# A new load plan, visit order and PSUM evacuation plan for the Strassen-style weight-gradient kernel: 20 paired loads, merged input transfers, a per-visit Scalar share and an explicit order for the final additions

A Trainium2 kernel in Tile, reviewed for correctness before it was run.

## The reference

~~~python
import numpy as np
def setup_inputs():
    batch, m, k, n = 16, 512, 1024, 768
    return {
        "input": np.random.randn(batch, m, k).astype(np.float32),
        "grad_output": np.random.randn(batch, m, n).astype(np.float32),
    }
def reference(input: np.ndarray, grad_output: np.ndarray) -> np.ndarray:
    grad_weight = np.einsum('bmk,bmn->kn', input, grad_output)
    return grad_weight.astype(np.float32)
import numpy as _np_drawn
_drawn = setup_inputs
def setup_inputs():
    _np_drawn.random.seed(62786533)
    return _drawn()
~~~

## The kernel before

This version passed the check below.

~~~python
from contextlib import ExitStack
import concourse.bass as bass
import concourse.tile as tile
from concourse import bass_utils, mybir
from concourse._compat import with_exitstack
P = 128
LOADS = "sssPssssPsPsPPPPPPPPPPPPPPPsssss"
ORDER = (
    "A1 C1!0,0,0,0 D1 D2!0,0,0,0 A2 B1 B2 B3!0,0,0,0 A3 C4!0,0,0,0 A4 A5 B4 B5 B6!0,0,0,0 A6 "
    "C6!0,0,0,0 D6 6A7 D8!0,0,0,0 A8 o1!0,0,0,0 A9 B8!0,0,0,0 A10 C9 C10!0,0,0,0 A11 "
    "q1!0,0,0,0 A12 D12 A13 D13 A14!0,0,0,0 D14!0,0,0,0 n1 C14!0,0,0,0 B13 B14 6n2!0,0,0,0 "
    "B15 p1 p2!0,0,0,0 B16!0,0,0,0 m1 m2 A17!0,0,1,1 D18 4m3!0,0,0,0 D19 D20 B18!0,0,0,0 "
    "C18!0,0,1,1 A21 D21 4A22!0,0,0,0 D22 o4!2,0,1,1 q4 2D23!3,0,0,0 q5 n5 3n6!0,0,0,0 q6 p5 "
    "p6!6,0,0,0 q7 o7!1,0,0,2 m7 3q8!1,0,0,0 m8 A25 A26!5,0,0,0 m9 p9!1,0,0,2 D27 "
    "3m10!1,0,0,0 D28 n10!3,0,0,2 D29 A29!2,0,1,1 o11 2o12!2,0,0,0 D30 q12 4D31!1,0,0,0 q13 "
    "p12 p13!5,0,0,0 q14 m14!2,1,0,1 n14!2,0,0,2 q15 o15 4q16!0,0,0,0 o16 D34!2,0,1,1 "
    "A34!1,1,0,3 o17 n17 3o18!0,0,0,0 n18!0,0,0,0 A35 m18!0,0,0,0 A39 q18!0,0,0,0 p18!0,0,0,0 "
    "A41 A43 C22 C24 C26 A46!13,0,0,0 B23 B24 B28!6,0,0,0 C28!5,0,0,0 D46!0,0,0,0 "
).split()
WARMUP = [512] * 10 + [128] * 2
PAIRS_HELD = 14
SUMS_HELD = 9
CARRIED = (2, 3)
COPIED = CARRIED or (1, 3)
@with_exitstack
def kernel_body(
    ctx: ExitStack,
    tc: tile.TileContext,
    input: bass.AP,
    grad_output: bass.AP,
    out: bass.AP,
):
    nc = tc.nc
    bf16 = mybir.dt.bfloat16
    f32 = mybir.dt.float32
    B, M, K = input.shape
    _, _, N = grad_output.shape
    S = B * M // P
    KH = K // 2
    NH = N // 2
    Q = KH // P
    X = input.rearrange("b m k -> (b m) k")
    G = grad_output.rearrange("b m n -> (b m) n")
    OUT = out.rearrange("(ks p) n -> p ks n", p=P)
    head = ctx.enter_context(tc.tile_pool(name="head", bufs=1))
    pairs = ctx.enter_context(tc.tile_pool(name="pairs", bufs=PAIRS_HELD))
    sums = ctx.enter_context(tc.tile_pool(name="sums", bufs=SUMS_HELD))
    accp = ctx.enter_context(tc.tile_pool(name="accp", bufs=1))
    psum = ctx.enter_context(tc.tile_pool(name="psum", bufs=1, space=bass.MemoryType.PSUM))
    acc = accp.tile([P, 2 * Q, N], f32, name="acc")
    macc = accp.tile([P, 5, Q, NH], f32, name="macc")
    SLOT = {"n": 0, "p": 1, "m": 2, "o": 3, "q": 4}
    E = mybir.EngineType
    ctx.enter_context(tc.manual_schedule(engines={E.PE, E.DVE, E.Activation}))
    xf = [pairs.tile([P, K], f32, name=f"xf{s}", tag="xp") for s in range(2)]
    gf = pairs.tile([P, N], f32, name="gf", tag="gp")
    nc.sync.dma_start(out=gf[:, 0:NH], in_=G[0:P, 0:NH])
    nc.scalar.dma_start(out=xf[0], in_=X[0:P, :])
    nc.sync.dma_start(out=gf[:, NH:N], in_=G[0:P, NH:N])
    nc.scalar.dma_start(out=xf[1], in_=X[P : 2 * P, :])
    ones = nc.const_aps.tensor(1.0, (P, P), bf16)
    wps = psum.tile([P, 512], f32, name="bank7")
    for cols in WARMUP:
        nc.tensor.matmul(
            wps[:, 0:cols],
            ones,
            nc.const_aps.tensor(1.0, (P, cols), bf16),
            start=True,
            stop=True,
        )
    items = []
    xg = []
    for u, kind in enumerate(LOADS):
        pool = pairs if u else head
        xp = pool.tile([P, 2, K], bf16, name="xp", tag="xp")
        gp = pool.tile([P, 2, N], bf16, name="gp", tag="gp")
        for h in range(2):
            s = 2 * u + h
            if s > 0:
                nc.gpsimd.dma_start(out=gp[:, h, :], in_=G[s * P : (s + 1) * P, :])
            if s > 1:
                nc.gpsimd.dma_start(out=xp[:, h, :], in_=X[s * P : (s + 1) * P, :])
            if kind == "s":
                items.append(("s", xp[:, h, :], gp[:, h, :]))
        if kind == "P":
            items.append(("P", xp, gp))
        xg.append((xp, gp))
    opened = {}
    extra = {}
    def sum_g1(i):
        _, xp, gp = items[i]
        ge = sums.tile([P, 3, NH], bf16, name="ge")
        xe = sums.tile([P, 3, KH], bf16, name="xe")
        extra[i] = (xe, ge)
        g = gp.rearrange("p m (h n) -> p m h n", h=2)
        nc.vector.tensor_add(out=ge[:, 0:2, :], in0=g[:, :, 0, :], in1=g[:, :, 1, :])
    def sum_g2(i):
        _, xp, gp = items[i]
        nc.vector.tensor_add(out=extra[i][1][:, 2, :], in0=gp[:, 0, 0:NH], in1=gp[:, 1, NH:N])
    def sum_g3(i):
        _, xp, gp = items[i]
        g = gp.rearrange("p m (h n) -> p (m h) n", h=2)
        nc.vector.tensor_sub(out=g[:, 1:3, :], in0=g[:, 1:3, :], in1=g[:, 3::-3, :])
    def sum_x1(i):
        _, xp, gp = items[i]
        xe = extra[i][0]
        nc.vector.tensor_add(out=xe[:, 0:2, :].rearrange("p a k -> p (a k)"), in0=xp[:, 0, :], in1=xp[:, 1, :])
    def sum_x2(i):
        _, xp, gp = items[i]
        nc.vector.tensor_add(out=extra[i][0][:, 2, :], in0=xp[:, 0, 0:KH], in1=xp[:, 1, KH:K])
    def sum_x3(i):
        _, xp, gp = items[i]
        x = xp.rearrange("p m (h k) -> p (m h) k", h=2)
        nc.vector.tensor_sub(out=x[:, 1:3, :], in0=x[:, 1:3, :], in1=x[:, 0::3, :])
    def settled(row, q):
        for p, (_, banks) in opened.items():
            assert p not in ("CD" if row else "AB") or not banks[q][1]
    def share(row, slots, q):
        settled(row, q)
        dst = acc[:, row + q, :].rearrange("p (h n) -> p h n", h=2)
        nc.vector.tensor_add(out=dst, in0=dst, in1=macc[:, slots, q, :])
    def top1(q):
        share(0, slice(2, 4), q)
    def top2(q):
        share(0, slice(1, 5, 3), q)
    def top3(q):
        settled(0, q)
        c = acc[:, q, 0:NH]
        nc.vector.tensor_sub(out=c, in0=c, in1=macc[:, 4, q, :])
    def low1(q):
        share(Q, slice(0, 3, 2), q)
    def low2(q):
        share(Q, slice(1, 4, 2), q)
    def low3(q):
        settled(Q, q)
        c = acc[:, Q + q, NH:N]
        nc.vector.tensor_sub(out=c, in0=c, in1=macc[:, 0, q, :])
    filler = []
    for i, item in enumerate(items):
        if item[0] == "P":
            filler += [(f, i) for f in (sum_g1, sum_g2, sum_g3, sum_x1, sum_x2, sum_x3)]
    if filler:
        filler += [(f, q) for q in range(Q) for f in (top1, top2, top3)]
        filler += [(f, q) for q in range(Q) for f in (low1, low2, low3)]
    filler.reverse()
    def fill(n):
        for _ in range(n):
            f, i = filler.pop()
            f(i)
    def round_by(engine, dst, src, c0, c1):
        copy = nc.vector.tensor_copy if engine == "DVE" else nc.scalar.copy
        copy(out=dst[:, c0:c1], in_=src[:, c0:c1])
    x0, x1, g0 = items[0][1], items[1][1], items[0][2]
    round_by("DVE", g0, gf, 0, 192)
    round_by("ACT", g0, gf, 192, NH)
    round_by("DVE", x0, xf[0], 0, P)
    round_by("ACT", x0, xf[0], 2 * P, 4 * P)
    round_by("DVE", x0, xf[0], P, 2 * P)
    round_by("DVE", x0, xf[0], 4 * P, 6 * P)
    round_by("ACT", x0, xf[0], 6 * P, 8 * P)
    KINDS = {"A": "sP", "B": "s", "C": "s", "D": "sP"}
    streams = {
        p: [i for i, item in enumerate(items) if item[0] in KINDS.get(p, "P")] for p in "ABCDmnopq"
    }
    LAST_PAIR = max([i for i, item in enumerate(items) if item[0] == "P"], default=0)
    def operands(p, i, q):
        kind, x, g = items[i]
        k = slice(q * P, (q + 1) * P)
        k2 = slice(KH + q * P, KH + (q + 1) * P)
        left, right = slice(0, NH), slice(NH, N)
        if kind == "s":
            return x[:, k if p in "AB" else k2], g[:, left if p in "AC" else right]
        xe, ge = extra[i]
        return {
            "m": lambda: (xe[:, 2, k], ge[:, 2, :]),
            "n": lambda: (xe[:, 1, k], g[:, 0, left]),
            "o": lambda: (x[:, 0, k], g[:, 0, right]),
            "p": lambda: (x[:, 1, k2], g[:, 1, left]),
            "q": lambda: (xe[:, 0, k], g[:, 1, right]),
            "D": lambda: (x[:, 0, k2], ge[:, 0, :]),
            "A": lambda: (x[:, 1, k], ge[:, 1, :]),
        }[p]()
    def sum_of(p, q):
        if p in SLOT:
            return macc[:, SLOT[p], q, :]
        row = q if p in "AB" else Q + q
        return acc[:, row, 0:NH] if p in "AC" else acc[:, row, NH:N]
    done = {p: 0 for p in streams}
    fresh = {p: True for p in streams}
    slots = [0, 1]
    used = set()
    def visit(p, upto, close, ahead, last):
        items_now = streams[p][done[p] : upto]
        done[p] = upto
        opening = p not in opened
        if opening:
            tail = p in "ABCD" and streams[p][upto - len(items_now)] > LAST_PAIR - 2
            slot = slots.pop(0)
            banks = []
            for q in range(Q):
                name = f"bank{slot * Q + q}"
                bank = psum.tile([P, 512], f32, name=name)[:, 0:NH]
                carried = q in CARRIED and not fresh[p] and not tail
                if carried:
                    assert name in used
                    nc.scalar.copy(out=bank, in_=sum_of(p, q))
                used.add(name)
                banks.append((bank, carried))
            opened[p] = (slot, banks)
        slot, banks = opened[p]
        final = upto == len(streams[p])
        def mm(q, j):
            stat, mov = operands(p, items_now[j], q)
            bank, carried = banks[q]
            nc.tensor.matmul(
                bank,
                stat,
                mov,
                start=opening and j == 0 and not carried,
                stop=close and j == len(items_now) - 1,
                skip_group_check=carried,
            )
        def shut(q):
            fill(ahead[q])
            bank, carried = banks[q]
            dst = sum_of(p, q)
            if carried or (fresh[p] and q in COPIED):
                nc.scalar.copy(out=dst, in_=bank)
            elif fresh[p]:
                nc.vector.tensor_copy(out=dst, in_=bank)
            else:
                nc.vector.tensor_add(out=dst, in0=bank, in1=dst)
            if final and p in "ABCD":
                row = q if p in "AB" else Q + q
                c0 = 0 if p in "AC" else NH
                nc.sync.dma_start(out=OUT[:, row, c0 : c0 + NH], in_=dst)
        if len(items_now) == 1:
            for q in range(Q):
                mm(q, 0)
            if close:
                for q in range(Q):
                    shut(q)
        else:
            for q in range(Q):
                if last and q == Q - 1 and opening:
                    break
                for j in range(len(items_now)):
                    mm(q, j)
                if close:
                    shut(q)
            else:
                q = None
            if q is not None:
                fill(ahead[q])
                dst = sum_of(p, q)
                row = q if p in "AB" else Q + q
                b0 = 0 if p in "AC" else NH
                for c0, c1, name in ((0, 256, None), (256, NH, f"bank{slots[0] * Q}")):
                    bank = banks[q][0] if name is None else psum.tile([P, 512], f32, name=name)
                    for j in range(len(items_now)):
                        stat, mov = operands(p, items_now[j], q)
                        nc.tensor.matmul(
                            bank[:, 0 : c1 - c0],
                            stat,
                            mov[:, c0:c1],
                            start=j == 0,
                            stop=j == len(items_now) - 1,
                        )
                    d = dst[:, c0:c1]
                    nc.vector.tensor_add(out=d, in0=bank[:, 0 : c1 - c0], in1=d)
                    nc.sync.dma_start(out=OUT[:, row, b0 + c0 : b0 + c1], in_=d)
        if close:
            fresh[p] = False
            del opened[p]
            slots.append(slot)
    for n, step in enumerate(ORDER):
        step, _, ahead = step.partition("!")
        at = next(c for c in step if c.isalpha())
        before, upto = step.split(at)
        if n == 2:
            round_by("DVE", g0, gf, NH, N)
            round_by("DVE", x1, xf[1], 4 * P, 6 * P)
            round_by("ACT", x1, xf[1], 6 * P, 8 * P)
            round_by("DVE", x1, xf[1], 0, 2 * P)
            round_by("ACT", x1, xf[1], 2 * P, 4 * P)
        fill(int(before or 0))
        ahead = [int(a) for a in ahead.split(",")] if ahead else None
        visit(at, int(upto), ahead is not None, ahead, n == len(ORDER) - 1)
    assert not filler and not opened
_INS = ['input', 'grad_output']
_OUTS = [((1024, 768), 'float32')]
def kernel(**inputs):
    import numpy as _np
    import concourse.bacc as _bacc
    import concourse.tile as _tile
    from concourse import mybir as _mybir
    from concourse.bass_utils import run_bass_kernel_spmd as _run
    nc = _bacc.Bacc("TRN2", target_bir_lowering=False, num_devices=1)
    arrays, args = {}, []
    for name in _INS:
        a = _np.ascontiguousarray(inputs[name])
        if a.dtype.kind in "iu":
            a = a.astype(_np.int64)
        arrays[f"in_{name}_dram"] = a
        args.append(nc.dram_tensor(f"in_{name}_dram", a.shape, _mybir.dt.from_np(a.dtype), kind="ExternalInput").ap())
    for i, (shape, dtype) in enumerate(_OUTS):
        dt = _mybir.dt.from_np(_np.dtype(dtype))
        args.append(nc.dram_tensor(f"out_{i}_dram", shape, dt, kind="ExternalOutput").ap())
    with _tile.TileContext(nc) as tc:
        kernel_body(tc, *args)
    r = _run(nc, [arrays], core_ids=[0])
    got = tuple(r.results[0][f"out_{i}_dram"] for i in range(len(_OUTS)))
    return got[0]
~~~

## The change

The kernel computes the weight gradient as a bf16 contraction over 64 row slices, using seven products instead of eight on paired slices. The change raises the pairs from 18 to 20, loads everything from the ninth load on with one transfer per operand, and gives each visit its own count of banks that the Scalar engine seeds and evacuates. The order of the closing share additions becomes an explicit list, so that each can run as soon as its products are complete. The aim is to balance Vector and Scalar work and keep the TensorEngine fed.

~~~diff
--- before.py
+++ after.py
@@ -3,26 +3,30 @@
 import concourse.tile as tile
 from concourse import bass_utils, mybir
 from concourse._compat import with_exitstack
 P = 128
-LOADS = "sssPssssPsPsPPPPPPPPPPPPPPPsssss"
+LOADS = "ssssssssPPPPPPPPPPPPPPPPPPPPssss"
 ORDER = (
-    "A1 C1!0,0,0,0 D1 D2!0,0,0,0 A2 B1 B2 B3!0,0,0,0 A3 C4!0,0,0,0 A4 A5 B4 B5 B6!0,0,0,0 A6 "
-    "C6!0,0,0,0 D6 6A7 D8!0,0,0,0 A8 o1!0,0,0,0 A9 B8!0,0,0,0 A10 C9 C10!0,0,0,0 A11 "
-    "q1!0,0,0,0 A12 D12 A13 D13 A14!0,0,0,0 D14!0,0,0,0 n1 C14!0,0,0,0 B13 B14 6n2!0,0,0,0 "
-    "B15 p1 p2!0,0,0,0 B16!0,0,0,0 m1 m2 A17!0,0,1,1 D18 4m3!0,0,0,0 D19 D20 B18!0,0,0,0 "
-    "C18!0,0,1,1 A21 D21 4A22!0,0,0,0 D22 o4!2,0,1,1 q4 2D23!3,0,0,0 q5 n5 3n6!0,0,0,0 q6 p5 "
-    "p6!6,0,0,0 q7 o7!1,0,0,2 m7 3q8!1,0,0,0 m8 A25 A26!5,0,0,0 m9 p9!1,0,0,2 D27 "
-    "3m10!1,0,0,0 D28 n10!3,0,0,2 D29 A29!2,0,1,1 o11 2o12!2,0,0,0 D30 q12 4D31!1,0,0,0 q13 "
-    "p12 p13!5,0,0,0 q14 m14!2,1,0,1 n14!2,0,0,2 q15 o15 4q16!0,0,0,0 o16 D34!2,0,1,1 "
-    "A34!1,1,0,3 o17 n17 3o18!0,0,0,0 n18!0,0,0,0 A35 m18!0,0,0,0 A39 q18!0,0,0,0 p18!0,0,0,0 "
-    "A41 A43 C22 C24 C26 A46!13,0,0,0 B23 B24 B28!6,0,0,0 C28!5,0,0,0 D46!0,0,0,0 "
+    "A1:4 C1:4!0,0,0,0 B2:4!0,0,0,0 A2 D1:2 A3!0,0,0,0 D2 D3 D4 C4:4!0,0,0,0 D5 B5:2 D6!0,0,0,0 "
+    "B6 A6:2 B7 B8 A7 A8 A9!0,0,0,0 B9 C9:2 C10!0,0,0,0 B11 D11:2 B12 D13!0,0,0,0 A14:2 A15 B14 "
+    "B16!0,0,0,1 C16:2!2,0,1,2 A16 A17 D17:4!3,0,1,2 A18!0,0,0,0 n2:4!0,0,1,0 o1:2 m2:4 o2 "
+    "2o3!3,0,0,0 m3!0,0,0,0 q3:4!1,2,0,0 p1:4 p2 p4 3D20:3!3,0,0,1 p5 q5:2!2,0,0,0 A21:2!1,0,0,2 "
+    "p6 o6:2!2,0,0,1 n6:2 3p7!2,1,0,0 n7 m7:2!2,1,0,1 n8 q8:2!2,0,0,1 D24:2!2,0,1,1 n9 "
+    "o9:2!2,0,0,1 A25:2 2n10!2,0,0,0 A26 m10:2!2,0,0,1 p11:2 3A27!3,0,0,0 p12 D27:2!1,0,0,2 "
+    "q12:2!1,0,1,1 p13 o13:3!3,0,2,1 p14 n13:2!1,0,0,1 m14:2!1,0,1,2 p15 D30:2!2,0,0,1 "
+    "A31:2!1,1,0,2 q16:2!1,1,0,1 p16 n16:2!2,1,0,0 p17 1m17:2!2,0,0,1 o17:2!2,0,0,2 D34:2!1,0,1,1 "
+    "p18 p19 A34:4!4,1,1,0 p20!0,0,0,0 D35:0 o20:2!2,0,0,1 q20:2!1,0,0,1 n20:2!0,1,0,1 "
+    "D37!0,0,0,0 m20:4!0,0,1,0 A35:0 A36 B19:0 B20 A39 A41 A44!11,0,0,0 B23 C17:0 B24!2,0,0,0 "
+    "C24!2,0,0,0 D44:0!4,0,0,0 "
+).split()
+SHARES = (
+    "l20 l21 t20 t21 t22 t23 t30 t31 t32 t33 t10 t11 t12 t13 l22 l23 l10 l11 l12 l13 l30 l31 l32 "
+    "l33 "
 ).split()
 WARMUP = [512] * 10 + [128] * 2
 PAIRS_HELD = 14
 SUMS_HELD = 9
-CARRIED = (2, 3)
-COPIED = CARRIED or (1, 3)
+MERGED = 8
 @with_exitstack
 def kernel_body(
     ctx: ExitStack,
     tc: tile.TileContext,
@@ -73,13 +77,17 @@
     for u, kind in enumerate(LOADS):
         pool = pairs if u else head
         xp = pool.tile([P, 2, K], bf16, name="xp", tag="xp")
         gp = pool.tile([P, 2, N], bf16, name="gp", tag="gp")
+        if u >= MERGED:
+            rows = slice(2 * u * P, 2 * (u + 1) * P)
+            nc.gpsimd.dma_start(out=gp, in_=G[rows, :].rearrange("(p m) n -> p m n", m=2))
+            nc.gpsimd.dma_start(out=xp, in_=X[rows, :].rearrange("(p m) k -> p m k", m=2))
         for h in range(2):
             s = 2 * u + h
-            if s > 0:
+            if s > 0 and u < MERGED:
                 nc.gpsimd.dma_start(out=gp[:, h, :], in_=G[s * P : (s + 1) * P, :])
-            if s > 1:
+            if s > 1 and u < MERGED:
                 nc.gpsimd.dma_start(out=xp[:, h, :], in_=X[s * P : (s + 1) * P, :])
             if kind == "s":
                 items.append(("s", xp[:, h, :], gp[:, h, :]))
         if kind == "P":
@@ -138,11 +146,10 @@
     filler = []
     for i, item in enumerate(items):
         if item[0] == "P":
             filler += [(f, i) for f in (sum_g1, sum_g2, sum_g3, sum_x1, sum_x2, sum_x3)]
-    if filler:
-        filler += [(f, q) for q in range(Q) for f in (top1, top2, top3)]
-        filler += [(f, q) for q in range(Q) for f in (low1, low2, low3)]
+    share_by = {"t1": top1, "t2": top2, "t3": top3, "l1": low1, "l2": low2, "l3": low3}
+    filler += [(share_by[c[:2]], int(c[2:])) for c in SHARES]
     filler.reverse()
     def fill(n):
         for _ in range(n):
             f, i = filler.pop()
@@ -188,9 +195,9 @@
     done = {p: 0 for p in streams}
     fresh = {p: True for p in streams}
     slots = [0, 1]
     used = set()
-    def visit(p, upto, close, ahead, last):
+    def visit(p, upto, byact, close, ahead, last):
         items_now = streams[p][done[p] : upto]
         done[p] = upto
         opening = p not in opened
         if opening:
@@ -199,20 +206,22 @@
             banks = []
             for q in range(Q):
                 name = f"bank{slot * Q + q}"
                 bank = psum.tile([P, 512], f32, name=name)[:, 0:NH]
-                carried = q in CARRIED and not fresh[p] and not tail
+                act = q >= Q - byact
+                carried = act and not fresh[p]
+                assert not (carried and tail)
                 if carried:
                     assert name in used
                     nc.scalar.copy(out=bank, in_=sum_of(p, q))
                 used.add(name)
-                banks.append((bank, carried))
+                banks.append((bank, carried, act))
             opened[p] = (slot, banks)
         slot, banks = opened[p]
         final = upto == len(streams[p])
         def mm(q, j):
             stat, mov = operands(p, items_now[j], q)
-            bank, carried = banks[q]
+            bank, carried, _ = banks[q]
             nc.tensor.matmul(
                 bank,
                 stat,
                 mov,
@@ -221,11 +230,11 @@
                 skip_group_check=carried,
             )
         def shut(q):
             fill(ahead[q])
-            bank, carried = banks[q]
+            bank, _, act = banks[q]
             dst = sum_of(p, q)
-            if carried or (fresh[p] and q in COPIED):
+            if act:
                 nc.scalar.copy(out=dst, in_=bank)
             elif fresh[p]:
                 nc.vector.tensor_copy(out=dst, in_=bank)
             else:
@@ -274,19 +283,21 @@
             del opened[p]
             slots.append(slot)
     for n, step in enumerate(ORDER):
         step, _, ahead = step.partition("!")
+        step, _, byact = step.partition(":")
         at = next(c for c in step if c.isalpha())
         before, upto = step.split(at)
+        if n == 1:
+            round_by("DVE", g0, gf, NH, N)
         if n == 2:
-            round_by("DVE", g0, gf, NH, N)
             round_by("DVE", x1, xf[1], 4 * P, 6 * P)
             round_by("ACT", x1, xf[1], 6 * P, 8 * P)
             round_by("DVE", x1, xf[1], 0, 2 * P)
             round_by("ACT", x1, xf[1], 2 * P, 4 * P)
         fill(int(before or 0))
         ahead = [int(a) for a in ahead.split(",")] if ahead else None
-        visit(at, int(upto), ahead is not None, ahead, n == len(ORDER) - 1)
+        visit(at, int(upto), int(byact or 0), ahead is not None, ahead, n == len(ORDER) - 1)
     assert not filler and not opened
 _INS = ['input', 'grad_output']
 _OUTS = [((1024, 768), 'float32')]
 def kernel(**inputs):
~~~

## The check

The check is the build for the chip, then a run in the instruction-level simulator with its race detector on. The run must end, and the outputs must be finite and agree with the reference within bounds. The ways it can end:

A. it passes
B. a data race: two accesses to the same memory (SBUF, PSUM or DRAM) that nothing orders, a PSUM bank conflict among them
C. a semaphore race: a wait that different increments can meet, or an increment or clear that is not ordered with a wait and can change what the wait sees
D. deadlock or hang: instructions wait on each other for ever, whether the build finds the cycle, the simulator stops, or the run times out
E. NaN or inf turns up in an output or on the way
F. wrong values: finite, but they differ from the reference by more than the check allows
G. a read of memory that was never written or still holds another tile's data, or an access out of bounds
H. the build refuses the kernel: no space, an operand or instruction that the hardware rules do not allow, or a check of the builder such as low-precision accumulation
I. the chip stops the program with an error

## The review, before the run

**Stream counts.** `LOADS` is 8 s, 20 P, 4 s, which gives 16 + 20 + 8 = 44 items. A and D have 44, B and C have 24, and m to q have 20. `ORDER` ends on A44, B24, C24, D44 and m20 to q20, and no visit is empty.

**Filler count.** There are 120 sums and 24 shares, 144 in all. The before and ahead numbers total 6 after C16, 12 after D17, 60 after n10, 90 after D30, 120 after o20 and 144 in D44. `assert not filler` holds.

**Operands ready (least trusted place).** For pair k, o and p need 6k+3 fills, n and q 6k+4, m 6k+5, and A and D 6k+6. A visit's own ahead fills come after the matmuls of bank 0, so the count on entry decides. Many visits meet the need exactly:
- A17 has 6; `2o3` has 15; p4 has 21; `3D20` has 24; q5 has 28.
- p7 has 39; n8 has 46; n10 has 58; p11 has 63; p15 has 87.
- q16 has 94; m17 has 101; D34 has 108; p19 has 111; p20 has 117.

None is short, so no product reads an unwritten `xe`/`ge` or an unmodified block.

**Shares.** l20 and l21 run in q20, after p20 and o20 close. t20 and t21 run in n20, after q20. t22 runs in m20. The 11 fills in A44's first `shut` are t23, t30–t33, t10–t13, l22 and l23, so every top share precedes the first top output. l1 finishes before C's first output. The l3 shares touch only D's half and precede D's output. A, B, C and D are then open with byact 0, so `settled` passes and no share is lost under a seeded bank.

**Bank slots.** Walking the list, at most two streams are open and `slots.pop(0)` never meets an empty list. Before D44 the list is [1, 0]. D takes slot 1 and the split tail uses bank0, whose last reader, C, has been issued.

**Seeded banks.** Now q = 0 and 1 may also be carried. The matmuls then run with start false onto a Scalar write. The Trainium skill's PSUM page says such writes leave the written-bits alone, so earlier matmuls must have set them. Slot 0 opens with A1 and slot 1 with C1, both fresh with start true over the same 384 columns. `assert name in used` guards this. Tail visits (A35, D35, B19, C17, D44) use byact 0, so the tail assertion passes.

**Input slots.** In the worst (rotating) case `xp` of load u needs load u−14 dead. Singles die by D17. Load 22 (pair 14) needs pair 0, which dies at p1. Load 27 needs pair 5, dead at A25; load 31 needs pair 9, dead at o13. All come well before first use. `gp` is similar.

**Sum slots.** With 9 slots, pair k needs pair k−9. `ge` of pair 9 is written in o9 while pair 0 died at m2. `xe` of pair 17 is written in o17 while pair 8 died at q12. There is no cycle.

**Merged loads.** `"(p m) n -> p m n"` is applied alike to X and G, so row 2p+m meets its own partner; contraction order does not matter. Shapes match `[P, 2, N]` and `[P, 2, K]`. The transfers cast, and the skill's DMA page requires GpSimd for that, which is kept. `u < MERGED` prevents a second load.

**Start.** B2 now reads g0's right half at step 2, and its rounding moved to n == 1. x1 is fully rounded at n == 2 before the visit.

**Parsing and tuples.** Three-field banks are unpacked correctly in `mm`, `shut`, `settled` (which uses index 1) and the split tail. `share_by` keys match the codes.

**Space and numerics.** Pools are unchanged. Two more pairs raise the bf16 error only slightly.

Chances: A 93%, B 1%, C 0.5%, D 1.5%, E 0.5%, F 1.5%, G 0.5%, H 1%, I 0.5%.
Forecast: A

## The result

The version passed the check. It also gave the right result on a Trainium2 chip.

## Which parts matter

Each of these was run through the same check:

- the change without its part at lines 23 to 81 (from `CARRIED = (2, 3)`) of the kernel before: passed the check

## Why

The version passed the simulator check and gave the right result on a chip. The reasons below come from the code. Only one part has a run of its own.

**Operands.** `visit` issues bank 0's matmuls before `shut(0)` calls `fill(ahead[0])`, so the fills popped before a visit decide what its first matmuls read. Pair k (from 0) needs 6k+3 fills for o and p, 6k+4 for n and q, 6k+5 for m, and 6k+6 for A and D. Counted through `ORDER`, every visit has enough, and many have no spare:
- A17 enters with 6, `2o3` with 15 and p4 with 21.
- q5 enters with 28, D34 with 108 and p20 with 117.

Once the sums are issued earlier in the code, Tile's tracking makes the matmul wait for them. If one of C16's fills had moved past A17, A17 would have read `x[:,1,k]` before `sum_x3` changed it, giving finite wrong values. If one fill had moved past q5, q5 would have read an unwritten `xe[:, 0, k]`. Both slips are not run.

**Count of fills.** There are 20 pairs with 6 sums each and 24 entries in `SHARES`, 144 in all. The numbers in `ORDER` also total 144, so `assert not filler` holds.

**Shares.** The sums are used up at the end of o20.
- l20 and l21 fall in q20, after p20 and o20 have closed. t20 and t21 fall in n20, after q20.
- t22 falls in m20. The 11 fills before A44's first evacuation finish the top shares, after m20 has closed.
- The l1 shares end before C's first output. The l3 shares touch only `NH:N`, which is D's half.

The A, B, C and D visits open during these fills have byact 0. With a seeded bank, `nc.scalar.copy(out=dst, in_=bank)` would overwrite the added share. The assertion in `settled` stops the build first.

**Seeded banks.** A carried bank is written by `nc.scalar.copy(out=bank, in_=sum_of(p, q))` and then receives matmuls with `start` false. The Trainium skill's PSUM page says that Scalar writes leave the written-bits alone, and that such a matmul adds only where a bit is set. A1 uses slot 0 and C1 slot 1. Both are fresh, so both start with `start` true over the 384 columns `0:NH` on all four banks. Every later opening uses the same columns, and among the visits narrower pieces appear only in the last step. The 128-column warm-up matmuls on bank7 come before C1. Seeding a bank whose bits were clear would have lost the seed (not run).

**Slots.** `slots.pop(0)` never meets an empty list. The list is [1, 0] before D44, so D takes slot 1 and the split piece takes bank0. In the sums pool of 9, pair 17's `xe` is first written in o17. Under rotation it reuses pair 8's slot, whose last reader, q12, stands earlier in the code.

**Merged loads.** `"(p m) n -> p m n"` and `"(p m) k -> p m k"` place the same row in the same partition and half for both operands. A contraction can take its rows in any order. Rearranging only one operand would have multiplied unrelated rows (not run). With lines 23 to 81 put back, which restores the per-slice transfers, the check also passed. For passing this check the new plan therefore does not depend on the merging.

**Not settled.** No run isolates the new `ORDER`, `SHARES` or byact numbers. No error figure for 20 pairs instead of 18 is shown. Any gain in speed is not shown.

## On a chip

The chip run is reported right, so for this input the simulator pass carried over. A simulator pass alone leaves open whether the real written-bits keep the Scalar seeds; that they should rests on the Trainium skill's PSUM page and on the `start` matmuls of A1 and C1. How the outcome varies over other inputs or repeated runs rests on nothing shown.

## The review in hindsight

The forecast was right. The deciding step was the rule that "the count on entry decides", followed by a running fill count against 6k+3 to 6k+6. It shows how tight the new `ORDER` is and that no visit is short. The walk through `slots`, the placing of the shares and the slot reuse in the pools also hold when recounted.

Three points need a note. "`assert name in used` guards this" is brief: the assertion stops a bank's first opening from being seeded, so that opening uses `start` true. That its matmuls cover the same 384 columns rests on the review's other clause.

The rounding of g0's right half did not have to move for B2: at n == 2 it already stood before `visit`, so the move only issues it earlier.

"Two more pairs raise the bf16 error only slightly" was given without a number. The pass agrees with it but does not measure it.

## What to carry to other kernels

When a schedule is a hand-written list, keep a running count of the work issued before each step and compare it with what that step reads, because a matching total says nothing about order. When accumulation is seeded by a Scalar or Vector write into PSUM, look for an earlier matmul that set the written-bits over the same columns and quadrants, and check that no later `start` matmul in that bank and quadrant left any of them clear. When a load regroups the rows of a contraction, check that both operands are regrouped alike.
